# A change to a kernel

A Trainium2 kernel in raw Bass. Each change is traced through the code before it is run; then its result is given, and at the end why.

## The inputs

From the reference program:

~~~python
D_MODEL = 1024
BATCH = 1
SEQ = 512
DEPTH = 2
GRID_W = 64
CTX_LEN = 256
Q_BLOCK = 128
ROPE_THETA = 10000.0
EPS = 1e-6
GQA_HEADS = 6
GQA_KV_HEADS = 2
GQA_HEAD_DIM = 64
GQA_WIDTH = GQA_HEADS * GQA_HEAD_DIM
DIFF_HEADS = 4
DIFF_QK_DIM = 32
DIFF_V_DIM = 64
DIFF_WIDTH = DIFF_HEADS * DIFF_V_DIM
MLA_HEADS = 6
MLA_NOPE = 64
MLA_ROPE = 32
MLA_V = 64
MLA_Q_RANK = 192
MLA_KV_RANK = 128
MLA_WIDTH = MLA_HEADS * MLA_V
MIX_WIDTH = GQA_WIDTH + DIFF_WIDTH + MLA_WIDTH
IN_SIZES = (
    GQA_HEADS * GQA_HEAD_DIM,
    GQA_KV_HEADS * GQA_HEAD_DIM,
    GQA_KV_HEADS * GQA_HEAD_DIM,
    2 * DIFF_HEADS * DIFF_QK_DIM,
    2 * DIFF_HEADS * DIFF_QK_DIM,
    DIFF_HEADS * DIFF_V_DIM,
    MLA_Q_RANK,
    MLA_KV_RANK,
    MLA_ROPE,
    GQA_WIDTH,
    DIFF_WIDTH,
    MLA_WIDTH,
)
IN_COLS = int(sum(IN_SIZES))
IN_SPLITS = tuple(int(s) for s in np.cumsum(IN_SIZES)[:-1])
DEEPNORM_ALPHA = (2.0 * DEPTH) ** 0.25
DEEPNORM_BETA = (8.0 * DEPTH) ** -0.25
def setup_inputs(seed: int = 0) -> dict:
    key = jax.random.key(seed)
    ks = jax.random.split(key, 21)
    def nrm(k, shape, s):
        return jax.random.normal(k, shape, jnp.float32) * s
    def gain(k, shape):
        return 1.0 + 0.02 * jax.random.normal(k, shape, jnp.float32)
    return {
        "x": nrm(ks[0], (BATCH, SEQ, D_MODEL), 1.0),
        "c": nrm(ks[1], (BATCH, D_MODEL), 1.0),
        "ctx": nrm(ks[2], (BATCH, CTX_LEN, D_MODEL), 1.0),
        "c_ctx": nrm(ks[3], (D_MODEL,), 1.0),
        "w_ada": nrm(ks[4], (DEPTH, D_MODEL, 3 * D_MODEL), 0.5 * D_MODEL ** -0.5),
        "b_ada": nrm(ks[5], (DEPTH, 3 * D_MODEL), 0.02),
        "w_in": nrm(ks[6], (DEPTH, D_MODEL, IN_COLS), D_MODEL ** -0.5),
        "gqa_q_g": gain(ks[7], (DEPTH, GQA_HEAD_DIM)),
        "gqa_k_g": gain(ks[8], (DEPTH, GQA_HEAD_DIM)),
        "diff_lq1": nrm(ks[9], (DEPTH, DIFF_QK_DIM), 0.1),
        "diff_lk1": nrm(ks[10], (DEPTH, DIFF_QK_DIM), 0.1),
        "diff_lq2": nrm(ks[11], (DEPTH, DIFF_QK_DIM), 0.1),
        "diff_lk2": nrm(ks[12], (DEPTH, DIFF_QK_DIM), 0.1),
        "diff_subln_g": gain(ks[13], (DEPTH, DIFF_V_DIM)),
        "mla_q_g": gain(ks[14], (DEPTH, MLA_Q_RANK)),
        "w_uq": nrm(ks[15], (DEPTH, MLA_Q_RANK, MLA_HEADS * (MLA_NOPE + MLA_ROPE)), MLA_Q_RANK ** -0.5),
        "mla_kv_g": gain(ks[16], (DEPTH, MLA_KV_RANK)),
        "w_ukv": nrm(ks[17], (DEPTH, MLA_KV_RANK, MLA_HEADS * (MLA_NOPE + MLA_V)), MLA_KV_RANK ** -0.5),
        "w_out": nrm(ks[18], (DEPTH, MIX_WIDTH, D_MODEL), DEEPNORM_BETA * MIX_WIDTH ** -0.5),
        "ln_g": gain(ks[19], (DEPTH, D_MODEL)),
        "ln_b": nrm(ks[20], (DEPTH, D_MODEL), 0.02),
    }
def setup_inputs(seed=0):
    import zlib
    import numpy as np
    out = dict(_drawn_inputs(seed))
    spreads = {}
    factors = {'ctx': 6.198,
     'c_ctx': 3.474,
     'b_ada': 8.0,
     'gqa_q_g': 8.0,
     'gqa_k_g': 8.0,
     'diff_lq1': 8.0,
     'diff_lk1': 8.0,
     'diff_lq2': 8.0,
     'diff_lk2': 8.0,
     'diff_subln_g': 8.0,
     'mla_q_g': 8.0,
     'w_uq': 8.0,
     'mla_kv_g': 8.0,
     'w_ukv': 4.22}
    for name, (base, spread) in spreads.items():
        noise = np.random.default_rng([zlib.crc32(name.encode()), seed]).standard_normal(out[name].shape)
        drawn = base * np.exp(spread * noise) if base else spread * noise
        out[name] = __import__('jax').numpy.asarray(drawn.astype(out[name].dtype))
    for name, factor in factors.items():
        out[name] = (out[name] * factor).astype(out[name].dtype)
    return out
~~~

## The kernel

This version passes the check below. Parts that the changes do not touch are left out, as marked.

~~~python
import math
from contextlib import ExitStack
import numpy as np
import concourse.bass as bass
from concourse import mybir
F32 = mybir.dt.float32
F32R = mybir.dt.float32r
ACT = mybir.ActivationFunctionType
ALU = mybir.AluOpType
AX = mybir.AxisListType
P = 128
D = 1024
KD = D // P
DEPTH = 2
NCTX, NLAT = 256, 512
NTOK = NCTX + NLAT
TILES = NTOK // P
CT = NCTX // P
GRID_W = 64
EPS = 1e-6
ALPHA = (2.0 * DEPTH) ** 0.25
GROUPS = [list(range(CT)), list(range(CT, TILES))]
CHUNKS = [
# ... lines 24 to 30 left out
WIDTH = [sum(w for _, w in c) for c in CHUNKS]
CHUNK_ORDER = [0, 1, 2, 4, 3, 5]
RANK_Q, RANK_KV = 192, 128
UQ = 96
NUNIT = 20
NSLOT = 4
VH = 12
SCALE = {"gqa": 64 ** -0.5, "diff": 32 ** -0.5, "mla": 96 ** -0.5}
def family(u):
    return "gqa" if u < 6 else "diff" if u < 14 else "mla"
def value_head(u):
    return u // 3 if u < 6 else 2 + (u - 6) // 2 if u < 14 else u - 8
def gate_column(u):
    return 64 * u if u < 6 else 384 + 64 * ((u - 6) // 2) if u < 14 else 640 + 64 * (u - 14)
def blocks_of(u):
    return {0: (0, 3), 2: (1, None), 4: (2, None), 6: (4, 6), 10: (5, 7)}.get(u)
def q_tiles(L):
    return list(range(TILES)) if L < DEPTH - 1 else GROUPS[1]
def chunk_tiles(L, c):
    return GROUPS[1] if L == DEPTH - 1 and c >= 4 else list(range(TILES))
def chunk_cols(L, c, t):
    if L == DEPTH - 1 and t < CT:
        return {0: (256, 512), 1: (0, 384), 2: (256, 512), 3: (96, 352)}[c]
    return 0, WIDTH[c]
def score_steps(L):
    return list(range(TILES)) + (["ctx"] if L < DEPTH - 1 else [])
def count(keys):
    return {k: n + 1 for n, k in enumerate(keys)}
def transposed_blocks(L, first):
    return [("tp", L, b, g) for b in range(first, first + 4) for g in range(2)
            if not (L == DEPTH - 1 and g == 0 and b in (0, 1, 2, 4, 5))]
def compressed_blocks(L):
    return [("tc", L, j, g) for j in range(4) for g in range(2)
            if not (L == DEPTH - 1 and g == 0 and j < 2)]
def layer_uses(L):
    before = []
    if L == 0:
        before.append(("cT", L))
    before += [("ada", L, ch) for ch in range(6)] + [("adaT", L)]
    before += [("xT", L, g, k) for g in range(2) for k in range(KD)]
    for c in CHUNK_ORDER:
# ... lines 72 to 78 left out
    after = [("hT", L, g, k) for g in gs for k in range(KD)]
# ... lines 80 to 82 left out
USES, AFTER_ATTENTION = [], []
# ... lines 84 to 88 left out
USE = {k: n for n, k in enumerate(USES)}
BY_DVE = ("tp", "tc", "hT", "y", "adaT")
N_FREE_DVE = count([k for k in USES if k[0] in BY_DVE])
N_FREE_ACT = count([k for k in USES if k[0] not in BY_DVE])
PIECES, SLICES = [], []
for _L in range(DEPTH):
    PIECES += [("ada", _L, ch, kp) for ch in range(6) for kp in range(KD // 2)]
    for _c in CHUNK_ORDER:
        PIECES += [("in", _L, _c, kp) for kp in range(KD // 2)]
# ... lines 98 to 102 left out
PIECE = {k: n for n, k in enumerate(PIECES)}
NRAW = 3
N_SLICE = count(SLICES)
RING_SLICES = [s for s in SLICES if s[0] == "in" or (s[0] == "out" and s[2] == 0)]
RING_AT = {s: n for n, s in enumerate(RING_SLICES)}
N_USED = count([s for s in RING_SLICES if s[3] < KD - 1])
NW = 3
def piece_of(s):
    return (s[0], s[1], s[2], s[3] // 2)
def last_slice(p):
    return (p[0], p[1], p[2], 2 * p[3] + 1) if p[0] in ("in", "out") else p
N_ADA = count([p for p in PIECES if p[0] == "ada" and p[3] < KD // 2 - 1])
# ... lines 115 to 118 left out
ROOTS = []
# ... lines 120 to 125 left out
N_ROOT = count(ROOTS)
UNITS = [(L, u) for L in range(DEPTH) for u in range(NUNIT)]
UN = {k: n for n, k in enumerate(UNITS)}
N_UNIT = count(UNITS)
def mla_parts(L):
    return [("q", 1), ("k", 1)] + ([("q", 0)] if L < DEPTH - 1 else []) + [("k", 0)]
RING, MAXES, MROWS, OTRS, SPLITS, MLAS = [], [], [], [], [], []
STEPS = range(-4, NUNIT + 1)
# ... lines 134 to 144 left out
N_RINGB = count(RING)
N_MAX = count(MAXES)
N_SPLIT = count(SPLITS)
N_MLA = count(MLAS)
N_P = count([r for r in RING if r[2] == "s"])
N_RING_FREE = count([r for r in RING if r[2] == "mla"])
UNIT_END = [N_P[L, u, "s", score_steps(L)[-1]] for L, u in UNITS]
N_GATE = count([(L, u) for L, u in UNITS if family(u) != "diff" or u % 2])
N_NORMED = count([(L, u) for L, u in UNITS if family(u) == "diff" and u % 2])
DMAS = {"gqa": 7, "diff": 7, "mla": 3}
STACKED = {}
for _n, (_L, _u) in enumerate(UNITS):
    STACKED[_n] = STACKED.get(_n - NSLOT, 0) + 16 * DMAS[family(_u)]
def hybrid_layers(nc, x, c, ctx_in, c_ctx, w_ada, b_ada, w_in, gqa_q_g, gqa_k_g, lam_vec, subln_g,
                  mla_q_g, w_uq, mla_kv_g, w_ukv, w_out, ln_g, ln_b, rope64, rope32, rope_t, out):
    x_mid = nc.dram_tensor("x_mid", (NTOK, D), F32).ap()
    with ExitStack() as stack:
        def sb(name, shape, dt=F32):
            return stack.enter_context(nc.sbuf_tensor(name, shape, dt))
        def sem(name):
            return stack.enter_context(nc.semaphore(name))
# ... lines 166 to 178 left out
        gate_row = sb("gate_row", [2, D])
        r64 = sb("r64", [P, 2, TILES - CT, 64])
        r32 = sb("r32", [P, 2, TILES - CT, 32])
        rt = sb("rt", [P, NLAT])
        gains = sb("gains", [P, DEPTH, 2, 64])
        mgain = sb("mgain", [P, DEPTH, RANK_Q + RANK_KV])
        sgain = sb("sgain", [P, DEPTH, 64])
        lam_in = sb("lam_in", [P, DEPTH, 4, 32])
        lam = sb("lam", [P, DEPTH, 4])
        ident = sb("ident", [P, P])
# ... lines 189 to 193 left out
        stats = sb("stats", [P, TILES, 2, 6])
        mean_var = sb("mean_var", [P, TILES, 2])
        var = sb("var", [P, 48])
        rstd = sb("rstd", [P, 48])
        half = sb("half", [P, 48])
        negmax = sb("negmax", [P, 2, TILES])
        m_row = sb("m_row", [TILES, 2, P], F32R)
        rec = sb("rec", [P, TILES])
        banks = stack.enter_context(nc.psum_tensor("banks", [P, 8, 512], F32))
        h_t = area_a[:].rearrange("p (s k n) -> p s k n", s=2, k=KD)
        slots = area_a[:].rearrange("p (s f n) -> p s f n", s=NSLOT, f=4)
        xb = area_b[:].rearrange("p (t d) -> p t d", t=TILES)
        qk_t = area_b[:].rearrange("p (b n) -> p b n", b=8)
        gates = area_g
        ends = area_g[:].rearrange("p t d -> p (t d)").rearrange("p (t d) -> p t d", d=D)
        ada_row = area_z[0:2].rearrange("p t n -> p (t n)")
        uq = w_split[0:UQ].rearrange("p a b n -> p (a b n)").rearrange("p (s j n) -> p s j n", s=2, j=2)
        b_row = o_t[0:1].rearrange("p (b n) -> p b n", b=2)
        c_rows = scr[0:16, 1, 0:P]
        ROW = {"gqa": 64, "diff": 96, "mla": 96}
        def bank(use):
            return banks[:, USE[use] % 8, :]
        consts_in = sem("consts_in")
        x_in = sem("x_in")
        ends_in = sem("ends_in")
        bias_in = sem("bias_in")
        raw_in = [sem(f"raw_in{i}") for i in range(NRAW)]
        stack_in = [sem(f"stack_in{i}") for i in range(NSLOT)]
        mrow_in = [sem(f"mrow_in{i}") for i in range(NSLOT)]
        stored = sem("stored")
        pool_const = sem("pool_const")
        dve_const = sem("dve_const")
        w_hi = sem("w_hi")
        w_lo = sem("w_lo")
        w_used = sem("w_used")
        ada_used = sem("ada_used")
        filled = sem("filled")
        free_act = sem("free_act")
        free_dve = sem("free_dve")
        var_ready = sem("var_ready")
        root_ready = sem("root_ready")
        xn_ready = sem("xn_ready")
        h_ready = sem("h_ready")
        z_ready = sem("z_ready")
        hi_ready = sem("hi_ready")
        split_hi = sem("split_hi")
        split_lo = sem("split_lo")
# ... lines 241 to 263 left out
        NH = [k for k in USES if k[0] == "xT"]
        N_H = count([k[1:] for k in NH])
        N_Z = count([(L, c_, t) for L in range(DEPTH) for c_ in (0, 2, 3) for t in range(TILES)
                     if not (c_ == 2 and t < CT)])
        N_HI = count([k for k in USES if k[0] in ("tc", "hT")])
        N_XN = count([(L, t) for L in range(DEPTH) for t in range(TILES)])
        N_NEW = count([(L, t) for L in range(DEPTH) for t in q_tiles(L)])
        NX = [TILES * 16, TILES * 32, TILES * 32 + len(GROUPS[1]) * 16]
        DOTS = 2
        def stacked(eng, n):
            for m in range(max(n - NSLOT + 1, 0), n + 1):
                eng.wait_ge(stack_in[m % NSLOT], STACKED[m])
        def freed(eng, use):
            n = USE[use] - 8
            if n >= 0:
                k = USES[n]
                if k[0] in BY_DVE:
                    eng.wait_ge(free_dve, N_FREE_DVE[k])
                else:
                    eng.wait_ge(free_act, N_FREE_ACT[k])
        def tokens(g):
            return slice(GROUPS[g][0] * P, (GROUPS[g][-1] + 1) * P)
        def qcols(L):
            return slice(0 if L < DEPTH - 1 else NCTX, NTOK)
        def bcast(ap, n):
            return ap.unsqueeze(2).broadcast_to((ap.shape[0], ap.shape[1], n))
        def across(ap, m):
            return ap.unsqueeze(1).broadcast_to((ap.shape[0], m, ap.shape[1]))
        block = stack.enter_context(nc.Block())
        @block.sync
        def _(sp):
            def x_rows(L, t):
                if L:
                    return x_mid[t * P:(t + 1) * P, :]
                return ctx_in[0, t * P:(t + 1) * P, :] if t < CT else x[0, (t - CT) * P:(t - CT + 1) * P, :]
            def load_piece(p):
                n = PIECE[p]
                kind, L, a, kp = p
                if n >= NRAW:
                    q = PIECES[n - NRAW]
                    if q[0] == "ada" and q in N_ADA:
                        sp.wait_ge(ada_used, N_ADA[q])
                    elif q[0] == "ada":
                        sp.wait_ge(filled, USE[q[:3]] + 1)
                    else:
                        sp.wait_ge(w_lo, N_SLICE[last_slice(q)])
                slot = w_raw[:, n % NRAW]
                done = raw_in[n % NRAW]
                if kind == "ada":
                    if kp == 0:
                        if a >= 2:
                            sp.wait_ge(filled, USE["ada", L, a - 2] + 1)
                        sp.dma_start(b_row[:, a % 2, :], b_ada[L:L + 1, a * 512:(a + 1) * 512]).then_inc(bias_in, 16)
                    src = w_ada[L, kp * 256:(kp + 1) * 256, a * 512:(a + 1) * 512]
                    sp.dma_start(slot, src.rearrange("(k p) n -> p k n", k=2)).then_inc(done, 16)
                elif kind == "in":
                    at = 0
                    for i, (c0, w) in enumerate(CHUNKS[a]):
                        src = w_in[L, kp * 256:(kp + 1) * 256, c0:c0 + w].rearrange("(k p) n -> p k n", k=2)
                        sp.dma_start(slot[:, :, at:at + w], src).then_inc(done, 16)
                        at += w
                elif kind == "uq":
                    sp.dma_start(slot[0:UQ].rearrange("p a n -> p (a n)")[:, 0:576],
                                 w_uq[L, a * UQ:(a + 1) * UQ, :]).then_inc(done, 16)
                elif kind == "ukv":
                    sp.dma_start(slot.rearrange("p a n -> p (a n)")[:, 0:768], w_ukv[L]).then_inc(done, 16)
                else:
                    src = w_out[L, kp * 256:(kp + 1) * 256, a * 512:(a + 1) * 512]
                    sp.dma_start(slot, src.rearrange("(k p) n -> p k n", k=2)).then_inc(done, 16)
            sp.dma_start(c_rows[0:8, :], c.rearrange("a (k p) -> (a k) p", p=P)).then_inc(consts_in, 16)
            sp.dma_start(c_rows[8:16, :], c_ctx.rearrange("(k p) -> k p", p=P)).then_inc(consts_in, 16)
            for p in PIECES[:NRAW]:
                load_piece(p)
            for t in range(TILES):
                sp.dma_start(xb[:, t, :], x_rows(0, t)).then_inc(x_in, 16)
            sp.dma_start(r64[:].rearrange("p s t n -> p (s t) n"), rope64.rearrange("s (t p) n -> p (s t) n", p=P)).then_inc(consts_in, 16)
            sp.dma_start(r32[:].rearrange("p s t n -> p (s t) n"), rope32.rearrange("s (t p) n -> p (s t) n", p=P)).then_inc(consts_in, 16)
            sp.dma_start(rt[64:128, :], rope_t).then_inc(consts_in, 16)
            for L in range(DEPTH):
                sp.dma_start(gains[:, L, 0, :], gqa_q_g[L].partition_broadcast(P)).then_inc(consts_in, 16)
                sp.dma_start(gains[:, L, 1, :], gqa_k_g[L].partition_broadcast(P)).then_inc(consts_in, 16)
                sp.dma_start(mgain[:, L, 0:RANK_Q], mla_q_g[L].partition_broadcast(P)).then_inc(consts_in, 16)
                sp.dma_start(mgain[:, L, RANK_Q:], mla_kv_g[L].partition_broadcast(P)).then_inc(consts_in, 16)
                sp.dma_start(sgain[:, L, :], subln_g[L].partition_broadcast(P)).then_inc(consts_in, 16)
                for i in range(4):
                    sp.dma_start(lam_in[:, L, i, :], lam_vec[i][L].partition_broadcast(P)).then_inc(consts_in, 16)
            def move(dst, src):
                return sp.dma_start(dst.bitcast(F32), src.bitcast(F32))
            def load_unit(L, u):
                n = UN[L, u]
                s = slots[:, n % NSLOT]
                done = stack_in[n % NSLOT]
                if n >= NSLOT:
                    sp.wait_ge(p_used, UNIT_END[n - NSLOT])
                q = qcols(L)
                if family(u) == "gqa":
                    r = 64 * (u % 2)
                    k = 64 * (u // 3)
                    first = max(v for v in (0, 2, 4) if v <= u)
                    sp.wait_ge(split_lo, N_SPLIT[L, first])
                    rows = [(0, 0, 64, 0, r, q), (0, 64, 128, 1, r, q), (1, 0, 64, 0, r, q),
                            (2, 0, 64, 2, k, slice(0, NTOK)), (2, 64, 128, 2, k, slice(0, NTOK)),
                            (3, 0, 64, 3, k, slice(0, NTOK))]
                    one = s[64:65, 3, :]
                    w = 64
                elif family(u) == "diff":
                    r = k = 32 * ((u - 6) % 4)
                    sp.wait_ge(split_lo, N_SPLIT[L, 6 if u < 10 else 10])
                    rows = [(0, 0, 32, 0, r, q), (0, 32, 64, 1, r, q), (0, 64, 96, 0, r, q),
                            (2, 0, 32, 2, k, slice(0, NTOK)), (2, 32, 64, 2, k, slice(0, NTOK)),
                            (2, 64, 96, 3, k, slice(0, NTOK))]
                    one = s[96:97, 2, :]
                    w = 32
                else:
                    sp.wait_ge(free_dve, N_FREE_DVE[compressed_blocks(L)[-1]])
                    rows = []
                    for f, j in ((2, 6), (3, 7)):
                        move(s[64:96, f, :], cmp_t[64:96, j, :]).then_inc(done, 16)
                    one = s[96:97, 2, :]
                    w = 0
                for f, r0, r1, part, src, cols in rows:
                    move(s[r0:r1, f, cols], parts[src:src + w, part, cols]).then_inc(done, 16)
                if n == 0:
                    sp.wait_ge(dve_const, 1)
                move(one.rearrange("o (t n) -> o t n", n=P), across(ones_r[:], TILES)).then_inc(done, 16)
            def load_maxrow(L, u):
                n = UN[L, u]
                sp.wait_ge(mrow_ready, n + 1)
                nt = len(q_tiles(L))
                f = 1 if family(u) == "gqa" else 0
                row = ROW[family(u)]
                dst = slots[row:row + 1, n % NSLOT, f, qcols(L)].rearrange("o (t n) -> o t n", t=nt)
                move(dst, m_row[0:nt, n % 2, :]).then_inc(mrow_in[n % NSLOT], 16)
            for L in range(DEPTH):
                for p in [p for p in PIECES if p[1] == L and p[0] != "out"][NRAW:]:
                    load_piece(p)
                sp.wait_ge(filled, USE["z", L, CHUNK_ORDER[-1], TILES - 1] + 1)
                for i in STEPS:
                    if 0 <= i + 3 < NUNIT:
                        load_unit(L, i + 3)
                    if 0 <= i + 1 < NUNIT:
                        load_maxrow(L, i + 1)
                    if i == 16:
                        for p in [("out", L, 0, kp) for kp in range(NRAW)]:
                            load_piece(p)
                gs = range(2) if L < DEPTH - 1 else [1]
                sp.wait_ge(filled, USE["hT", L, list(gs)[0], 0] + 1)
                if L:
                    sp.wait_ge(stored, 16 * TILES)
                for t in q_tiles(L):
                    sp.dma_start(xb[:, t, :], x_rows(L, t)).then_inc(x_in, 16)
                sp.wait_ge(filled, USE["hT", L, 1, KD - 1] + 1)
                sp.dma_start(ends[:, 2, :], ln_g[L].partition_broadcast(P)).then_inc(ends_in, 16)
                sp.dma_start(ends[:, 3, :], ln_b[L].partition_broadcast(P)).then_inc(ends_in, 16)
                for p in [p for p in PIECES if p[0] == "out" and p[1] == L][NRAW:]:
                    load_piece(p)
                if L < DEPTH - 1:
                    for p in [p for p in PIECES if p[1] == L + 1][:NRAW]:
                        load_piece(p)
                for t in q_tiles(L):
                    sp.wait_ge(x_new, N_NEW[L, t])
                    dst = x_mid[t * P:(t + 1) * P, :] if L < DEPTH - 1 else out[0, (t - CT) * P:(t - CT + 1) * P, :]
                    sp.dma_start(dst, xb[:, t, :]).then_inc(stored, 16)
            sp.wait_ge(stored, 16 * len(N_NEW))
        N_CONST = 16 * (5 + DEPTH * 9)
        def slice_used(eng, s):
            n = RING_AT[s] - NW
            if n >= 0:
                q = RING_SLICES[n]
                if q in N_USED:
                    eng.wait_ge(w_used, N_USED[q])
                elif q[0] == "in":
                    eng.wait_ge(filled, USE["z", q[1], q[2], TILES - 1] + 1)
                else:
                    eng.wait_ge(filled, USE["y", q[1], 0, TILES - 1] + 1)
        def late_slice(k):
            area, at = (cmp_t, k) if k < 6 else (parts, k - 6)
            flat = area[:].rearrange("p a n -> p (a n)")
            return [flat[:, (2 * at + i) * 512:(2 * at + i + 1) * 512] for i in range(2)]
        def w_views(s):
            kind, L, a, k = s
            raw = w_raw[:, PIECE[piece_of(s)] % NRAW]
            if kind == "out" and a == 1:
                hi, lo = late_slice(k)
                return [(raw[:, k % 2, :], hi, lo)]
            if kind in ("in", "out"):
                w = WIDTH[a] if kind == "in" else 512
                slot = RING_AT[s] % NW
# ... lines 452 to 459 left out
                def half_of(ap, at, z):
                    return ap[:, :, at:at + 32].rearrange("p h (r b q) -> p h r b q", r=2, b=2)[:, :, :, z, :]
                views.append((half_of(src, 64, 1 - ab), half_of(hi, 96, ab), half_of(lo, 96, ab)))
            return views
        def w_slot_ready(eng, s):
            if s[0] == "out" and s[2] == 1:
                eng.wait_ge(ring_filled, N_RINGB[s[1], NUNIT - 1, "mla", mla_parts(s[1])[-1]])
                stacked(eng, UN[s[1], NUNIT - 1])
            elif s[0] in ("in", "out"):
                slice_used(eng, s)
            if s[0] == "uq":
                eng.wait_ge(filled, USE["z", s[1], CHUNK_ORDER[-1], TILES - 1] + 1)
            if s[0] == "out" and s[2] == 0 and s[3] < NW:
                eng.wait_ge(ring_filled, N_RINGB[s[1], NUNIT - 1, "mla", mla_parts(s[1])[-1]])
        PASSES = {"gqa": [(2, 0, 128), (3, 1, 65)], "diff": [(2, 0, 97)], "mla": [(2, 0, 97), (2, 1, 96), (3, 0, 96)]}
        MAXROWS = {"gqa": 128, "diff": 96, "mla": 96}
        lat = slice(NCTX, NTOK)
        probs = area_z
        NP = 3
        @block.tensor
        def _(pe):
            def three(dst, a, b, first=True, last=True):
                nc.tensor.matmul(dst, a[0], b[0], start=first, stop=False)
                nc.tensor.matmul(dst, a[0], b[1], start=False, stop=False)
                return nc.tensor.matmul(dst, a[1], b[0], start=False, stop=last)
            def ada(L):
                for ch in range(6):
                    use = ("ada", L, ch)
                    freed(pe, use)
                    pe.wait_ge(bias_in, 16 * (6 * L + ch + 1))
                    nc.tensor.matmul(bank(use)[0:2, :], ones[0:1, 0:2], b_row[:, ch % 2, :], start=True, stop=False)
                    for kp in range(KD // 2):
                        p = ("ada", L, ch, kp)
                        slot = PIECE[p] % NRAW
                        pe.wait_ge(raw_in[slot], RAW_VALUE[p])
# ... lines 495 to 499 left out
                freed(pe, use)
                pe.wait_ge(free_act, N_FREE_ACT["ada", L, 3])
                for j in range(16):
                    mm = nc.tensor.transpose(bank(use)[:, 2 * j:2 * j + 2], ada_row[:, j * P:(j + 1) * P], ident[0:2, 0:2])
                mm.then_inc(filled, 1)
            def turn_x(L):
                for g in range(2):
                    for t in GROUPS[g]:
                        pe.wait_ge(xn_ready, N_XN[L, t])
                    for k in range(KD):
                        use = ("xT", L, g, k)
                        freed(pe, use)
                        for i, t in enumerate(GROUPS[g]):
                            mm = nc.tensor.transpose(bank(use)[:, i * P:(i + 1) * P], xb[:, t, k * P:(k + 1) * P], ident[:])
                        mm.then_inc(filled, 1)
            def project(L, c_):
# ... lines 516 to 533 left out
            def turn_blocks(L, first):
                for use in transposed_blocks(L, first):
                    _, _, b, g = use
                    freed(pe, use)
                    for i, t in enumerate(GROUPS[g]):
                        if (L, first // 2, t) in N_Z:
                            pe.wait_ge(z_ready, N_Z[L, first // 2, t])
                        else:
                            pe.wait_ge(free_act, N_FREE_ACT["z", L, first // 2, t])
                        mm = nc.tensor.transpose(bank(use)[:, i * P:(i + 1) * P],
                                                 area_z[:, t, (b - first) * P:(b - first + 1) * P], ident[:])
                    mm.then_inc(filled, 1)
            def turn_compressed(L):
                at = [(0, 96), (96, 192), (192, 320), (256, 352)]
                for use in compressed_blocks(L):
                    _, _, j, g = use
                    a, b = at[j]
                    freed(pe, use)
                    for i, t in enumerate(GROUPS[g]):
                        pe.wait_ge(z_ready, N_Z[L, 3, t])
                        mm = nc.tensor.transpose(bank(use)[0:b - a, i * P:(i + 1) * P], area_z[:, t, a:b], ident[:])
                    mm.then_inc(filled, 1)
            def mla_values(L):
                pe.wait_ge(w_lo, N_SLICE["ukv", L, 0, 0])
                for t in range(TILES):
                    use = ("vm", L, t)
                    freed(pe, use)
                    pe.wait_ge(free_dve, N_FREE_DVE["tc", L, 2, int(t >= CT)])
                    v = [ukv[:, i, :].rearrange("p (h n) -> p h n", h=6)[:, :, 64:128] for i in range(2)]
                    three(bank(use)[:, 0:384], [cmp_t[:, 4 + i, t * P:(t + 1) * P] for i in range(2)], v).then_inc(filled, 1)
            def ring_ready(r):
                if r >= NP:
                    k = RING[r - NP]
                    if k in N_P:
                        pe.wait_ge(p_ready, N_P[k])
                    else:
                        pe.wait_ge(ring_free, N_RING_FREE[k])
# ... lines 571 to 605 left out
            def turn_max(L, u):
                n = UN[L, u]
                tiles = q_tiles(L)
                pe.wait_ge(max_read, N_MAX[L, u, tiles[-1]])
                if n >= 3:
                    pe.wait_ge(o_read, n - 2)
                nc.tensor.transpose(banks[0:len(tiles), 7, 0:P], negmax[:, n % 2, tiles[0]:TILES], ident[:]).then_inc(mt_filled, 1)
# ... lines 613 to 642 left out
            def turn_output(L, u):
                n = UN[L, u]
                pe.wait_ge(o_copied, n + 1)
                pe.wait_ge(mrow_ready, min(n + 3, (L + 1) * NUNIT))
                if n:
                    pe.wait_ge(o_read, n)
                for i, t in enumerate(q_tiles(L)):
                    mm = nc.tensor.transpose(banks[:, 7, i * 65:(i + 1) * 65], o_t[0:65, t * P:(t + 1) * P], ident[0:65, 0:65])
                mm.then_inc(ot_filled, 1)
# ... lines 652 to 686 left out
                for k in range(KD):
                    s = ("out", L, 0, k)
                    slot = RING_AT[s] % NW
                    pe.wait_ge(w_lo, N_SLICE[s])
                    for t in q_tiles(L):
                        use = ("y", L, 0, t)
                        if k == 0:
                            freed(pe, use)
                        pe.wait_ge(free_dve, N_FREE_DVE["hT", L, int(t >= CT), k])
                        mm = three(bank(use), [h_t[:, i, k, t * P:(t + 1) * P] for i in range(2)],
                                   [w_split[:, slot, i, :] for i in range(2)], k == 0, k == KD - 1)
                        if k == KD - 1:
                            mm.then_inc(filled, 1)
                    if k < KD - 1:
                        mm.then_inc(w_used, 1)
                for t in q_tiles(L):
                    use = ("y", L, 1, t)
                    freed(pe, use)
                    for k in range(KD):
                        pe.wait_ge(w_lo, N_SLICE["out", L, 1, k])
                        mm = three(bank(use), [h_t[:, i, k, t * P:(t + 1) * P] for i in range(2)],
                                   late_slice(k), k == 0, k == KD - 1)
                    mm.then_inc(filled, 1)
            pe.wait_ge(consts_in, N_CONST)
            pe.wait_ge(pool_const, 1)
            nc.tensor.transpose(bank(("cT", 0))[:, 0:16], c_rows, ident[0:16, 0:16]).then_inc(filled, 1)
            pe.wait_ge(free_act, N_FREE_ACT["cT", 0])
            for L in range(DEPTH):
                ada(L)
                turn_x(L)
                for c_ in CHUNK_ORDER:
                    project(L, c_)
                    if c_ in (1, 4):
                        turn_blocks(L, 0 if c_ == 1 else 4)
                turn_compressed(L)
                mla_values(L)
                attend(L)
                project_out(L)
        @block.scalar
        def _(act):
            def copy(dst, src):
                return nc.scalar.activation(dst, src, ACT.Copy)
            def split_w(s):
                act.wait_ge(raw_in[PIECE[piece_of(s)] % NRAW], RAW_VALUE[piece_of(s)])
                w_slot_ready(act, s)
                for raw, hi, lo in w_views(s):
                    op = copy(hi, raw)
                op.then_inc(w_hi, 1)
            def evacuate_ada(L):
                for ch in range(6):
                    use = ("ada", L, ch)
                    act.wait_ge(filled, USE[use] + 1)
                    dst = ada_row[:, ch * 512:(ch + 1) * 512] if ch < 4 else gate_row[:, (ch - 4) * 512:(ch - 3) * 512]
                    copy(dst, bank(use)[0:2, :]).then_inc(free_act, 1)
            def modulate(L):
                act.wait_ge(free_dve, N_FREE_DVE["adaT", L])
                for g in range(2):
                    for k in range(KD):
                        use = ("xT", L, g, k)
                        n = N_H[L, g, k]
                        n_tok = len(GROUPS[g]) * P
                        act.wait_ge(filled, USE[use] + 1)
                        if n > 2:
                            act.wait_ge(h_ready, n - 2)
                        nc.scalar.activation(area_z[:, n % 2, 0:n_tok], bank(use)[:, 0:n_tok], ACT.Identity,
                                             bias=ada_col[:, k, 1 - g:2 - g], scale=ada_col[:, 8 + k, 1 - g:2 - g]).then_inc(free_act, 1)
# ... lines 753 to 767 left out
            def compressed_hi(L):
                for use in compressed_blocks(L):
                    _, _, j, g = use
                    act.wait_ge(filled, USE[use] + 1)
                    r0, r1, hi = [(0, 96, 0), (0, 96, 1), (0, 128, 4), (64, 96, 6)][j]
                    copy(cmp_t[r0:r1, hi, tokens(g)], bank(use)[r0:r1, 0:len(GROUPS[g]) * P]).then_inc(hi_ready, 1)
            def mla_copy(L, u):
                m = N_MLA[L, u]
                if m > 2:
                    act.wait_ge(mla_lo, m - 2)
                for part in mla_parts(L):
                    r = N_RINGB[L, u, "mla", part] - 1
                    what, g = part
                    rows = P if what == "q" else 64
                    act.wait_ge(ring_filled, r + 1)
                    copy(qk_t[0:rows, 2 * (m % 2) + (what == "k"), tokens(g)],
                         banks[0:rows, r % NP, 0:len(GROUPS[g]) * P]).then_inc(ring_free, 1)
            def mla_high(L, u):
                n, m = UN[L, u], N_MLA[L, u]
                act.wait_ge(mla_roped, m)
                if n >= NSLOT:
                    act.wait_ge(p_used, UNIT_END[n - NSLOT])
                s = slots[:, n % NSLOT]
                copy(s[0:96, 0, qcols(L)], qk_t[0:96, 2 * (m % 2), qcols(L)])
                copy(s[0:64, 2, :], qk_t[0:64, 2 * (m % 2) + 1, :]).then_inc(mla_hi, 1)
# ... lines 793 to 806 left out
            def exponent(L, u, step):
                r = N_RINGB[L, u, "s", step] - 1
                e = N_P[L, u, "s", step]
                act.wait_ge(ring_filled, r + 1)
                if e > NP:
                    act.wait_ge(p_used, e - NP)
                nc.scalar.activation(probs[:, (e - 1) % NP, :], banks[:, r % NP, :], ACT.Exp,
                                     scale=SCALE[family(u)]).then_inc(p_ready, 1)
            def copy_output(L, u):
                n = UN[L, u]
                if n:
                    act.wait_ge(ot_filled, n)
                act.wait_ge(p_used, UNIT_END[n])
                op = copy(o_t[0:65, lat], banks[0:65, 5, :])
                if L < DEPTH - 1:
                    op = copy(o_t[0:65, 0:NCTX], banks[0:65, 6, 0:NCTX])
                op.then_inc(o_copied, 1)
            def copy_maxrow(L, u):
                n = UN[L, u]
                nt = len(q_tiles(L))
                act.wait_ge(mt_filled, n + 1)
                if n >= 2:
                    act.wait_ge(mrow_in[(n - 2) % NSLOT], 16 * ((n - 2) // NSLOT + 1))
                copy(m_row[0:nt, n % 2, :], banks[0:nt, 7, 0:P]).then_inc(mrow_ready, 1)
# ... lines 831 to 893 left out
        def _(pool):
            seq = [0]
            def chain(op):
                seq[0] += 1
                op.then_inc(pool_seq, 1)
                pool.wait_ge(pool_seq, seq[0])
            def split_w(s):
                pool.wait_ge(w_hi, N_SLICE[s])
                for raw, hi, lo in w_views(s):
                    op = nc.gpsimd.tensor_tensor(lo, raw, hi.bitcast(F32), ALU.subtract)
                op.then_inc(w_lo, 1)
            def root(key, cols):
                pool.wait_ge(var_ready, N_ROOT[key])
                nc.gpsimd.tensor_tensor(rstd[:, cols], var[:, cols], half[:, cols], ALU.pow).then_inc(root_ready, 1)
            def gate(L, u):
                n = UN[L, u]
                ts = q_tiles(L)
                c0 = gate_column(u)
                g = gates[:, ts[0]:TILES, c0:c0 + 64]
                if (L, u) in N_NORMED:
                    pool.wait_ge(normed, N_NORMED[L, u])
                else:
                    pool.wait_ge(o_read, n + 1)
                nc.gpsimd.tensor_tensor(g, g, o_v[:, n % 2, ts[0]:TILES, :], ALU.mult).then_inc(gated, 1)
            def split_block(L, u):
                pool.wait_ge(split_hi, N_SPLIT[L, u])
                qb, kb = blocks_of(u)
                op = nc.gpsimd.tensor_tensor(parts[:, 1, qcols(L)], qk_t[:, qb, qcols(L)],
                                             parts[:, 0, qcols(L)].bitcast(F32), ALU.subtract)
                if kb is not None:
                    op = nc.gpsimd.tensor_tensor(parts[:, 3, :], qk_t[:, kb, :], parts[:, 2, :].bitcast(F32), ALU.subtract)
                op.then_inc(split_lo, 1)
# ... lines 926 to 934 left out
            for L in range(DEPTH):
# ... lines 936 to 966 left out
                for n, t in enumerate(ts + [None]):
                    if t is not None:
                        root(("out", L, t), slice(t, t + 1))
                    if n:
                        v = xb[:, ts[n - 1], :]
                        pool.wait_ge(scaled, N_NEW[L, ts[n - 1]])
                        nc.gpsimd.tensor_tensor(v, v, ends[:, 3, :], ALU.add).then_inc(x_new, 1)
        @block.vector
        def _(dve):
            seq = [0]
            def chain(op):
                seq[0] += 1
                op.then_inc(dve_seq, 1)
                dve.wait_ge(dve_seq, seq[0])
            def layer_stats(x_tile, t, key):
                for i in range(2):
                    op = nc.vector.bn_stats(stats[:, t, i, :], x_tile[:, i * 512:(i + 1) * 512])
                chain(op)
                chain(nc.vector.bn_aggr(mean_var[:, t, :], stats[:, t].rearrange("p a b -> p (a b)")))
                nc.vector.tensor_scalar(var[:, t:t + 1], mean_var[:, t, 1:2], EPS, None, ALU.add).then_inc(var_ready, 1)
            def normalize(x_tile, t, key):
                dve.wait_ge(root_ready, N_ROOT[key])
                return nc.vector.tensor_scalar(x_tile, x_tile, mean_var[:, t, 0:1], rstd[:, t:t + 1], ALU.subtract, ALU.mult)
# ... lines 990 to 993 left out
                def three_d(ap):
                    return ap.rearrange("p (h n) -> p h n", h=heads)
                def half_of(ap, z):
                    return ap.rearrange("p (h r b q) -> p h r b q", h=heads, r=2, b=2)[:, :, :, z, :]
# ... lines 998 to 1005 left out
            def gqa_rows(L):
                def heads_of(t):
                    return (4, 8) if L == DEPTH - 1 and t < CT else (0, 8)
# ... lines 1009 to 1019 left out
                for t in range(TILES):
# ... lines 1021 to 1025 left out
                    nq = 6 - h0
                    nc.vector.tensor_tensor(z3[:, 0:nq, :], z3[:, 0:nq, :], across(gains[:, L, 0, :], nq), ALU.mult)
                    op = nc.vector.tensor_tensor(z3[:, nq:, :], z3[:, nq:, :], across(gains[:, L, 1, :], 2), ALU.mult)
                    if t >= CT:
                        chain(op)
                        op = rope(z, 8, 16, r64, t)
                    op.then_inc(z_ready, 1)
                    dve.wait_ge(z_ready, N_Z[L, 0, t])
            def diff_rows(L):
                for t in GROUPS[1]:
                    dve.wait_ge(free_act, N_FREE_ACT["z", L, 2, t])
                    rope(area_z[:, t, :], 16, 8, r32, t).then_inc(z_ready, 1)
                    dve.wait_ge(z_ready, N_Z[L, 2, t])
            def mla_rows(L):
                def segments(t):
                    kv = (RANK_Q, RANK_Q + RANK_KV, 1)
                    return [kv] if L == DEPTH - 1 and t < CT else [(0, RANK_Q, 0), kv]
                for t in range(TILES):
                    dve.wait_ge(free_act, N_FREE_ACT["z", L, 3, t])
# ... lines 1045 to 1053 left out
                for t in range(TILES):
                    dve.wait_ge(root_ready, N_ROOT["mla", L, t])
                    for a, b, i in segments(t):
                        z = area_z[:, t, a:b]
                        op = nc.vector.scalar_tensor_tensor(out=z, in0=z, scalar=rstd[:, 8 * t + i:8 * t + i + 1],
                                                            in1=mgain[:, L, a:b], op0=ALU.mult, op1=ALU.mult)
                    if t >= CT:
                        op = rope(area_z[:, t, 320:352], 1, 8, r32, t)
                    op.then_inc(z_ready, 1)
                    dve.wait_ge(z_ready, N_Z[L, 3, t])
            def copy_blocks(L, first):
                for use in transposed_blocks(L, first):
                    _, _, b, g = use
                    dve.wait_ge(filled, USE[use] + 1)
                    nc.vector.tensor_copy(qk_t[:, b, tokens(g)], bank(use)[:, 0:len(GROUPS[g]) * P]).then_inc(free_dve, 1)
            def compressed_lo(L):
                for use in compressed_blocks(L):
                    _, _, j, g = use
                    dve.wait_ge(hi_ready, N_HI[use])
                    r0, r1, hi, lo = [(0, 96, 0, 2), (0, 96, 1, 3), (0, 128, 4, 5), (64, 96, 6, 7)][j]
                    nc.vector.tensor_tensor(cmp_t[r0:r1, lo, tokens(g)], bank(use)[r0:r1, 0:len(GROUPS[g]) * P],
                                            cmp_t[r0:r1, hi, tokens(g)].bitcast(F32), ALU.subtract).then_inc(free_dve, 1)
            def reduce_max(L, u, t):
                m = N_MAX[L, u, t]
                n = UN[L, u]
                dve.wait_ge(max_filled, m)
                if t == q_tiles(L)[0] and n >= 2:
                    dve.wait_ge(mt_filled, n - 1)
                src = banks[:, 3, 0:NCTX] if t < CT else banks[:, 3:5, 0:384]
                nc.vector.tensor_reduce(negmax[:, n % 2, t:t + 1], src, AX.X if t < CT else AX.XY, ALU.max,
                                        negate=True).then_inc(max_read, 1)
            def mla_rope(L, u):
                m = N_MLA[L, u]
                q = qk_t[:, 2 * (m % 2), lat]
                dve.wait_ge(ring_free, N_RING_FREE[L, u, "mla", mla_parts(L)[-1]])
                nc.vector.tensor_tensor(scr[64:96, 0, :], q[64:96], rt[64:96, :], ALU.mult)
                chain(nc.vector.tensor_tensor(scr[64:96, 1, :], q[96:128], rt[96:128, :], ALU.mult))
                nc.vector.tensor_tensor(q[64:96], scr[64:96, 0, :], scr[64:96, 1, :], ALU.add).then_inc(mla_roped, 1)
                dve.wait_ge(mla_roped, m)
            def mla_low(L, u):
                n, m = UN[L, u], N_MLA[L, u]
                s = slots[:, n % NSLOT]
                dve.wait_ge(mla_hi, m)
                nc.vector.tensor_tensor(s[0:96, 1, qcols(L)], qk_t[0:96, 2 * (m % 2), qcols(L)],
                                        s[0:96, 0, qcols(L)].bitcast(F32), ALU.subtract)
                nc.vector.tensor_tensor(s[0:64, 3, :], qk_t[0:64, 2 * (m % 2) + 1, :],
                                        s[0:64, 2, :].bitcast(F32), ALU.subtract).then_inc(mla_lo, 1)
            def output_rows(L, u):
# ... lines 1102 to 1113 left out
                if (L, u) in N_NORMED:
# ... lines 1115 to 1122 left out
                    chain(nc.vector.tensor_tensor(o, o, bcast(rstd[:, ts[0]:TILES], 64), ALU.mult))
                    nc.vector.tensor_tensor(o, o, across(sgain[:, L, :], nt), ALU.mult).then_inc(normed, 1)
            def attend(L):
                lam_init = 0.8 - 0.6 * math.exp(-0.3 * L)
                dve.wait_ge(lam_exp, L + 1)
                nc.vector.scalar_tensor_tensor(out=lam[:, L, 0:1], in0=lam[:, L, 3:4], scalar=-lam_init, in1=lam[:, L, 2:3],
                                               op0=ALU.add, op1=ALU.subtract)
                chain(nc.vector.tensor_scalar(sgain[:, L, :], sgain[:, L, :], 1.0 - lam_init, None, ALU.mult))
                for i in STEPS:
                    for j in range(8):
# ... lines 1133 to 1140 left out
            def finish(L):
# ... lines 1142 to 1148 left out
                dve.wait_ge(free_act, N_FREE_ACT["gt", L, 1, 1])
                dve.wait_ge(x_in, NX[1 + L])
                def residual(h, n, t):
                    use = ("y", L, h, t)
                    dst = xb[:, t, h * 512:(h + 1) * 512]
                    dve.wait_ge(filled, USE[use] + 1)
                    nc.vector.tensor_tensor(scr[:, n % 2, :], bank(use), ends[:, int(t >= CT), h * 512:(h + 1) * 512],
                                            ALU.mult).then_inc(free_dve, 1)
                    dve.wait_ge(free_dve, N_FREE_DVE[use])
                    chain(nc.vector.scalar_tensor_tensor(out=dst, in0=dst, scalar=ALPHA, in1=scr[:, n % 2, :],
                                                         op0=ALU.mult, op1=ALU.add))
                def scale_row(t):
                    chain(normalize(xb[:, t, :], t, ("out", L, t)))
                    nc.vector.tensor_tensor(xb[:, t, :], xb[:, t, :], ends[:, 2, :], ALU.mult).then_inc(scaled, 1)
                ts = q_tiles(L)
                for n, t in enumerate(ts):
                    residual(0, n, t)
                dve.wait_ge(ends_in, 32 * (L + 1))
                for n, t in enumerate(ts):
                    residual(1, n, t)
                    layer_stats(xb[:, t, :], t, ("out", L, t))
                    if n:
                        scale_row(ts[n - 1])
                scale_row(ts[-1])
            nc.vector.memset(ones_r[:].bitcast(F32), 1.0).then_inc(dve_const, 1)
            dve.wait_ge(consts_in, N_CONST)
            for L in range(DEPTH):
                for i in range(2):
                    at = 2 * L + i
                    op = nc.vector.tensor_tensor_reduce(out=scr[:, 0, 32 * at:32 * at + 32], in0=lam_in[:, L, 2 * i, :],
                                                        in1=lam_in[:, L, 2 * i + 1, :], scale=1.0, scalar=0.0, op0=ALU.mult,
                                                        op1=ALU.add, accum_out=lam[:, L, i:i + 1])
            op.then_inc(lam_dots, 1)
            dve.wait_ge(lam_dots, 1)
            for L in range(DEPTH):
                if L == 0:
                    dve.wait_ge(x_in, NX[0])
                else:
                    dve.wait_ge(x_new, len(N_NEW) - len(q_tiles(L)))
                for t in range(TILES):
                    layer_stats(xb[:, t, :], t, ("ln", L, t))
                if L:
                    dve.wait_ge(stored, 16 * TILES)
                for t in range(TILES):
                    normalize(xb[:, t, :], t, ("ln", L, t)).then_inc(xn_ready, 1)
                use = ("adaT", L)
                dve.wait_ge(filled, USE[use] + 1)
# ... lines 1196 to 1214 left out
_INS = ["x", "c", "ctx", "c_ctx", "w_ada", "b_ada", "w_in", "gqa_q_g", "gqa_k_g", "diff_lq1", "diff_lk1", "diff_lq2",
        "diff_lk2", "diff_subln_g", "mla_q_g", "w_uq", "mla_kv_g", "w_ukv", "w_out", "ln_g", "ln_b"]
def rope_rows(dim):
    half = dim // 2
    freqs = (np.float32(10000.0) ** (-np.arange(0, half, 2, dtype=np.float32) / np.float32(half))).astype(np.float32)
    at = np.arange(NLAT)
    tabs = []
    for pos in (at // GRID_W, at % GRID_W):
        ang = pos.astype(np.float32)[:, None] * freqs[None, :]
        tabs.append((np.cos(ang).astype(np.float32), np.sin(ang).astype(np.float32)))
    (cr, sr), (cc, sc) = tabs
    return np.stack([np.concatenate([cr, cr, cc, cc], 1), np.concatenate([-sr, sr, -sc, sc], 1)])
def kernel(**inputs):
# ... lines 1228 to 1236 left out
    for key, a in arrays.items():
        args[key] = nc.dram_tensor(key, a.shape, mybir.dt.from_np(a.dtype), kind="ExternalInput").ap()
    out = nc.dram_tensor("out_0_dram", (1, NLAT, D), F32, kind="ExternalOutput").ap()
    g = {name: args[f"in_{name}_dram"] for name in _INS}
    hybrid_layers(nc, g["x"], g["c"], g["ctx"], g["c_ctx"], g["w_ada"], g["b_ada"], g["w_in"], g["gqa_q_g"], g["gqa_k_g"],
                  [g["diff_lq1"], g["diff_lk1"], g["diff_lq2"], g["diff_lk2"]], g["diff_subln_g"], g["mla_q_g"], g["w_uq"],
                  g["mla_kv_g"], g["w_ukv"], g["w_out"], g["ln_g"], g["ln_b"],
                  args["rope64_dram"], args["rope32_dram"], args["rope_t_dram"], out)
    r = _run(nc, [arrays], core_ids=[0])
    return r.results[0]["out_0_dram"]
~~~

## The check

Each version is built for the chip and then run in the instruction-level simulator with its race detector on. The run must end, and the outputs must be finite and agree with the reference within bounds. A version can fail by a data race, a semaphore race, a deadlock, NaN or inf, wrong values, a read of memory that it has not written, or a refusal by the build. The simulator fills memory that was never written with NaN and refuses most reads of bytes that still belong to an earlier tile.

## Change 1, to the kernel above

~~~diff
--- before.py
+++ after.py
@@ -214,6 +214,7 @@
         def bank(use):
             return banks[:, USE[use] % 8, :]
         consts_in = sem("consts_in")
+        c_in = sem("c_in")
         x_in = sem("x_in")
         ends_in = sem("ends_in")
         bias_in = sem("bias_in")
@@ -330,23 +331,25 @@
                 else:
                     src = w_out[L, kp * 256:(kp + 1) * 256, a * 512:(a + 1) * 512]
                     sp.dma_start(slot, src.rearrange("(k p) n -> p k n", k=2)).then_inc(done, 16)
-            sp.dma_start(c_rows[0:8, :], c.rearrange("a (k p) -> (a k) p", p=P)).then_inc(consts_in, 16)
-            sp.dma_start(c_rows[8:16, :], c_ctx.rearrange("(k p) -> k p", p=P)).then_inc(consts_in, 16)
+            sp.dma_start(c_rows[0:8, :], c.rearrange("a (k p) -> (a k) p", p=P)).then_inc(c_in, 16)
+            sp.dma_start(c_rows[8:16, :], c_ctx.rearrange("(k p) -> k p", p=P)).then_inc(c_in, 16)
             for p in PIECES[:NRAW]:
                 load_piece(p)
-            for t in range(TILES):
-                sp.dma_start(xb[:, t, :], x_rows(0, t)).then_inc(x_in, 16)
-            sp.dma_start(r64[:].rearrange("p s t n -> p (s t) n"), rope64.rearrange("s (t p) n -> p (s t) n", p=P)).then_inc(consts_in, 16)
-            sp.dma_start(r32[:].rearrange("p s t n -> p (s t) n"), rope32.rearrange("s (t p) n -> p (s t) n", p=P)).then_inc(consts_in, 16)
-            sp.dma_start(rt[64:128, :], rope_t).then_inc(consts_in, 16)
-            for L in range(DEPTH):
-                sp.dma_start(gains[:, L, 0, :], gqa_q_g[L].partition_broadcast(P)).then_inc(consts_in, 16)
-                sp.dma_start(gains[:, L, 1, :], gqa_k_g[L].partition_broadcast(P)).then_inc(consts_in, 16)
-                sp.dma_start(mgain[:, L, 0:RANK_Q], mla_q_g[L].partition_broadcast(P)).then_inc(consts_in, 16)
-                sp.dma_start(mgain[:, L, RANK_Q:], mla_kv_g[L].partition_broadcast(P)).then_inc(consts_in, 16)
-                sp.dma_start(sgain[:, L, :], subln_g[L].partition_broadcast(P)).then_inc(consts_in, 16)
-                for i in range(4):
-                    sp.dma_start(lam_in[:, L, i, :], lam_vec[i][L].partition_broadcast(P)).then_inc(consts_in, 16)
+            def load_x():
+                for t in range(TILES):
+                    sp.dma_start(xb[:, t, :], x_rows(0, t)).then_inc(x_in, 16)
+            def load_consts():
+                sp.dma_start(r64[:].rearrange("p s t n -> p (s t) n"), rope64.rearrange("s (t p) n -> p (s t) n", p=P)).then_inc(consts_in, 16)
+                sp.dma_start(r32[:].rearrange("p s t n -> p (s t) n"), rope32.rearrange("s (t p) n -> p (s t) n", p=P)).then_inc(consts_in, 16)
+                sp.dma_start(rt[64:128, :], rope_t).then_inc(consts_in, 16)
+                for L in range(DEPTH):
+                    sp.dma_start(gains[:, L, 0, :], gqa_q_g[L].partition_broadcast(P)).then_inc(consts_in, 16)
+                    sp.dma_start(gains[:, L, 1, :], gqa_k_g[L].partition_broadcast(P)).then_inc(consts_in, 16)
+                    sp.dma_start(mgain[:, L, 0:RANK_Q], mla_q_g[L].partition_broadcast(P)).then_inc(consts_in, 16)
+                    sp.dma_start(mgain[:, L, RANK_Q:], mla_kv_g[L].partition_broadcast(P)).then_inc(consts_in, 16)
+                    sp.dma_start(sgain[:, L, :], subln_g[L].partition_broadcast(P)).then_inc(consts_in, 16)
+                    for i in range(4):
+                        sp.dma_start(lam_in[:, L, i, :], lam_vec[i][L].partition_broadcast(P)).then_inc(consts_in, 16)
             def move(dst, src):
                 return sp.dma_start(dst.bitcast(F32), src.bitcast(F32))
             def load_unit(L, u):
@@ -397,6 +400,9 @@
             for L in range(DEPTH):
                 for p in [p for p in PIECES if p[1] == L and p[0] != "out"][NRAW:]:
                     load_piece(p)
+                    if p == ("ada", 0, 2, 1):
+                        load_x()
+                        load_consts()
                 sp.wait_ge(filled, USE["z", L, CHUNK_ORDER[-1], TILES - 1] + 1)
                 for i in STEPS:
                     if 0 <= i + 3 < NUNIT:
@@ -425,7 +431,7 @@
                     dst = x_mid[t * P:(t + 1) * P, :] if L < DEPTH - 1 else out[0, (t - CT) * P:(t - CT + 1) * P, :]
                     sp.dma_start(dst, xb[:, t, :]).then_inc(stored, 16)
             sp.wait_ge(stored, 16 * len(N_NEW))
-        N_CONST = 16 * (5 + DEPTH * 9)
+        N_CONST = 16 * (3 + DEPTH * 8)
         def slice_used(eng, s):
             n = RING_AT[s] - NW
             if n >= 0:
@@ -707,7 +713,7 @@
                         mm = three(bank(use), [h_t[:, i, k, t * P:(t + 1) * P] for i in range(2)],
                                    late_slice(k), k == 0, k == KD - 1)
                     mm.then_inc(filled, 1)
-            pe.wait_ge(consts_in, N_CONST)
+            pe.wait_ge(c_in, 32)
             pe.wait_ge(pool_const, 1)
             nc.tensor.transpose(bank(("cT", 0))[:, 0:16], c_rows, ident[0:16, 0:16]).then_inc(filled, 1)
             pe.wait_ge(free_act, N_FREE_ACT["cT", 0])
~~~

### Trace

1. The diff in order.
 - A new semaphore `c_in`.
 - The two DMAs into `c_rows` (`scr[0:16, 1, 0:P]`) now increment `c_in` instead of `consts_in`.
 - The six loads of `xb` move into `load_x()`, and the loads of `r64`, `r32`, `rt`, `gains`, `mgain`, `sgain` and `lam_in` move into `load_consts()`. They still increment `x_in` and `consts_in`.
 - Both functions are called in the layer loop after piece `("ada", 0, 2, 1)`.
 - `N_CONST` goes from `16 * (5 + DEPTH * 9)` to `16 * (3 + DEPTH * 8)`.
 - The tensor engine waits `c_in` at 32 instead of `consts_in` at `N_CONST`.

2. `c_in`: two DMAs add 16 each, so the total is 32. The only printed wait is `pe.wait_ge(c_in, 32)`, just before `nc.tensor.transpose(bank(("cT", 0))[:, 0:16], c_rows, ...)`. The full total is required and no third DMA uses the name. Both halves of `c_rows`, rows 0 to 7 and 8 to 15, have landed when the transpose reads them. `ident` is covered by `pool_const`, which stays.

3. Do the moved calls run exactly once? The list for L = 0 is every piece other than "out", from index 3 onward. The "ada" pieces are numbered 4*ch + kp, so `("ada", 0, 2, 1)` is number 9, inside the list. For L = 1 the tuple has second element 1 and never matches. Each load is issued once.

4. Can the queue reach piece 9 without the constants?
 - Pieces 3 to 9 wait for the release of pieces 0 to 6. Piece 3 reuses the slot of piece 0 (`ada`, ch 0, kp 0), through `ada_used`. Piece 6 waits for piece 3 (ch 0, kp 3), through `filled` at USE(ada 0)+1, which is 2, because cT has use 0 and ada 0 has use 1. Piece 9 waits for piece 6 (ch 1, kp 2), through `ada_used`.
 - The bias load for ch 2 also waits for `filled` at 2.
 - All of these come from the tensor engine's `ada(0)`. That engine needs `c_in`, `pool_const`, the freed cT bank, `bias_in` and the raw pieces.
 - `freed` adds no wait for ada uses 1 to 6, since USE - 8 is negative.
 - The remaining link is `free_act` for cT, issued by the scalar engine in left-out lines. If that engine waited there for `lam_dots` before cT, a cycle would exist. The lines are left out, so nothing is concluded from them.

5. Does DVE block something the early ada work needs? DVE now waits `consts_in` until after piece 9. Its first printed outputs before that are `ones_r` and `dve_const`. Its `adaT` evacuation is needed only by `modulate`, after `ada`. The printed part of `ada` reads `ones`, `b_row` and raw pieces, with no DVE product in view. No printed wait closes a cycle.

6. Did the removed PE wait on `consts_in` protect anything else? The transpose reads `c_rows` and `ident`. The rope tables and gains are read by DVE, which keeps `dve.wait_ge(consts_in, N_CONST)`. The dot products write `scr[:, 0, 0:128]`, while `c_rows` is `scr[.., 1, ..]`, so the two regions are disjoint. `xb` is first read by `layer_stats` after `x_in` at NX[0] = 96, and six loads give exactly 96. Those reads stay guarded.

7. The constant `N_CONST`, counted by hand.
 - Old: 2 for `c_rows`, 3 for `r64`, `r32` and `rt`, and per layer gains 2, mgain 2, sgain 1 and `lam_in` 4, which is 9. The sum is 5 + 18 = 23 DMAs, or 368, and `16 * (5 + 2*9)` is 368. That agrees.
 - New: 3 + 2*9 = 21 DMAs, or 336. The changed line gives `16 * (3 + 2*8)` = 304.
 - The inner body of `load_consts` still issues all nine per layer: two `gains`, two `mgain`, one `sgain`, and `for i in range(4)` on `lam_in`. The wait is 32 short, the amount of two whole DMAs.

8. Could something else make 304 a safe value? `load_consts` contains no wait between its 21 DMAs, so all can be in flight together. The Trainium skill's DMA page states that completion is not FIFO per issuing engine, and that when DMAs in flight share a semaphore an intermediate value does not tell which bytes have landed. A sum of 304 out of 336 can be reached by many different sets of increments: the first 19 DMAs, another 19, or partial counts from all 21. The wait at 304 is therefore met by different increments. Nothing on the SP queue separates the last 32 from the first 304.

9. What does the early pass expose? After the wait, DVE runs `tensor_tensor_reduce` with `in0=lam_in[:, L, 2 * i, :]` and `in1=lam_in[:, L, 2 * i + 1, :]`. For L = 0, i = 0 it reads entries 0 and 1. The last trip, L = 1, i = 1, reads `lam_in[:, 1, 2]` and `lam_in[:, 1, 3]`, which are the last two DMAs issued. Even under issue-order completion, 304 stands before those two are counted, so these reads are unordered with their writes. A stale read there would be a read of unwritten bytes. Under another completion order `r64`, `gains` or `sgain` could be the late ones. No later printed DVE wait raises the required count. The following `x_in` wait counts other DMAs.

10. Other uses of `consts_in`: every printed use is the DVE wait. Waits in the left-out scalar and Pool lines would use the same short constant, if present, and could not repair the DVE one.

11. Weighing. The fault present on every schedule is the wait for 304 on a semaphore that 21 unordered DMAs raise to 336. It is met at the wait itself, before any read of `lam_in`. The data race on `lam_in[:, 1, 2:4]` and a possible read of unwritten bytes follow one step later, from the same cause. A deadlock through the hidden scalar-engine order is only a possibility. The forecast is that the check reports the semaphore race on `consts_in`, with the data race on `lam_in` as the nearest alternative.

Verdict before the run: it fails with a semaphore race (chance of passing: 4 in 100).

### Result

The version failed with a semaphore race.

~~~text
SemaphoreRace: DVE (I-9588) waits for semaphore $100 consts_in >= 304, which can be met by SP (I-81) (incremented it to 16), SP (I-82) (incremented it to 32), SP (I-83) (incremented it to 48), SP (I-84) (incremented it to 64), SP (I-85) (incremented it to 80), SP (I-86) (incremented it to 96), SP (I-87) (incremented it to 112), SP (I-88) (incremented it to 128), SP (I-89) (incremented it to 144), SP (I-90) (incremented it to 160), SP (I-91) (incremented it to 176), SP (I-92) (incremented it to 192), SP (I-93) (incremented it to 208), SP (I-94) (incremented it to 224), SP (I-95) (incremented it to 240), SP (I-96) (incremented it to 256), SP (I-97) (incremented it to 272), SP (I-98) (incremented it to 288), SP (I-99) (incremented it to 304) and also by SP (I-83) (incremented it to 48), SP (I-84) (incremented it to 64), SP (I-85) (incremented it to 80), SP (I-86) (incremented it to 96), SP 
~~~

## Trying a fix

Steps 7 and 8 found this: `load_consts` issues 3 + 2*9 = 21 DMAs, 336 in all, and the changed `N_CONST` is 304, the threshold in the message at DVE (I-9588). The SP increments I-83 to I-99 are among those constant loads; the message is cut after the second I-85.

~~~diff
--- before.py
+++ after.py
@@ -432,5 +432,5 @@
                     sp.dma_start(dst, xb[:, t, :]).then_inc(stored, 16)
             sp.wait_ge(stored, 16 * len(N_NEW))
-        N_CONST = 16 * (3 + DEPTH * 8)
+        N_CONST = 16 * (3 + DEPTH * 9)
         def slice_used(eng, s):
             n = RING_AT[s] - NW
~~~

With `N_CONST` at 16 * 21 = 336 the wait needs every increment of `consts_in`, so no subset can meet it and all of `lam_in` has landed. The two loads on `c_in` stay apart, with their full total of 32. The remaining risk is a left-out line of the scalar or Pool engine that waits for the lambda dots before the early ada work, which would deadlock, or one that relied on the old tensor wait. Chance of passing: 84 in 100.

The patched version passed the check.

The pass confirms that a wait at 336, the full total of the 21 loads, closes the race; it was not run on a chip. This cures the fault, adds no surplus order and keeps the change whole. The try's "cut after the second I-85" is false: the printed second list goes on to "SP (I-86) (incremented it to 96)". The forecast's deadlock risk rested on left-out lines and did not appear.

## Why change 1 failed

A wait on a semaphore that several DMAs in flight raise is sure only at their full total, where nothing orders the uncounted ones after the counted ones or after the wait. The Trainium skill's DMA page gives the reason: completion is not FIFO per issuing engine. Before the change, `N_CONST` equalled the total of every DMA on `consts_in`, and that protected the DVE reads. By that page a chip is exposed too: `lam_in[:, 1, 2:4]` could be read before it lands and corrupt `lam`. Not run.

The trace in hindsight. The forecast was right, and steps 7 and 8 decided it. Step 5 is false in one detail: the `adaT` evacuation is needed not only by `modulate`, since `freed` for `("xT", 0, 0, 7)`, use 15, also waits for it (use 7). That wait too comes after `ada`, so the conclusion stands. Step 5's list of what the printed part of `ada` reads also leaves out `ada_row` and `ident`. Steps 4 and 5 left a deadlock open, resting on left-out lines; the patched version passes with the loads in the same place, which settles that doubt for the simulator. Step 10 rested on left-out lines for other uses of `consts_in`; the message, as far as it is printed, names only the DVE wait.

To carry over. When DMAs are moved from one semaphore to another, recount those left on the old one, per-layer loops included, and, where nothing orders the uncounted ones after the counted ones or after the wait, check that a wait for them equals the full total of all that can be in flight by then, since a smaller value then does not say which of the in-flight DMAs have landed.
